# A change to a kernel

A Trainium2 kernel in raw Bass. Each change is traced through the code before it is run; then its result is given, and at the end why.

## The inputs

From the reference program:

~~~python
D_MODEL = 1024
BATCH = 1
SEQ = 512
DEPTH = 1
D_MIX = D_MODEL
HEAD_DIM = 64
GDN_HEADS = (D_MIX // 2) // HEAD_DIM
GDN_WIDTH = GDN_HEADS * HEAD_DIM
CONV_K = 4
CHUNK = 64
SWA_Q_HEADS = (D_MIX // 2) // HEAD_DIM
SWA_KV_HEADS = 2
SWA_GROUP = SWA_Q_HEADS // SWA_KV_HEADS
SWA_Q_WIDTH = SWA_Q_HEADS * HEAD_DIM
SWA_KV_WIDTH = SWA_KV_HEADS * HEAD_DIM
WINDOW = 128
BLOCK = 128
ROPE_THETA = 10000.0
N_GROUPS = 4
EXPERTS_PER_GROUP = 8
N_EXPERTS = N_GROUPS * EXPERTS_PER_GROUP
TOP_K = 2
D_EXPERT = D_MODEL // 4
EPS = 1e-6
IN_WIDTHS = (GDN_WIDTH, GDN_WIDTH, GDN_WIDTH, GDN_WIDTH, GDN_HEADS, GDN_HEADS,
             SWA_Q_WIDTH, SWA_KV_WIDTH, SWA_KV_WIDTH)
IN_WIDTH = sum(IN_WIDTHS)
MIX_OUT_WIDTH = GDN_WIDTH + SWA_Q_WIDTH
CTX_LEN = 256
GRID_W = 64
MIX_W = 2 * D_MODEL
SSD_HEADDIM = 64
SSD_W = 3 * MIX_W // 4
SSD_HEADS = SSD_W // SSD_HEADDIM
SSD_GROUPS = 4
SSD_HPG = SSD_HEADS // SSD_GROUPS
SSD_STATE = 128
SSD_CONV = 5
SSD_CHUNK = 128
N_EXPERTS_2 = 32
def setup_inputs(seed=0):
    out = dict(first_inputs(seed))
    for name, value in second_inputs(seed + 1).items():
        if name != "x":
            out[name + "_2"] = value
    return out
def setup_inputs(seed=0):
    import zlib
    import numpy as np
    out = dict(_drawn_inputs(seed))
    spreads = {}
    factors = {'b_ada': 3.31,
     'q_norm': 4.955,
     'k_norm': 5.755,
     'sinks': 64.0,
     'b_group': 8.0,
     'b_router': 7.848,
     'ctx_2': 6.586,
     'c_ctx_2': 5.926,
     'b_mod_2': 3.155,
     'norm1_w_2': 4.957,
     'norm2_w_2': 10.822,
     'conv_b_2': 25.744,
     'd_skip_2': 200.0,
     'ssd_norm_w_2': 17.064,
     'pool_scale_2': 3.242,
     'router_b_2': 16.623,
     'b1_2': 25.157,
     'b2_2': 64.0,
     'final_norm_w_2': 23.489}
    for name, (base, spread) in spreads.items():
        noise = np.random.default_rng([zlib.crc32(name.encode()), seed]).standard_normal(out[name].shape)
        drawn = base * np.exp(spread * noise) if base else spread * noise
        out[name] = jnp.asarray(drawn.astype(out[name].dtype))
    for name, factor in factors.items():
        out[name] = (out[name] * factor).astype(out[name].dtype)
    return out
~~~

## The kernel

This version passes the check below. Parts that the changes do not touch are left out, as marked.

~~~python
import concourse.bass as bass
from concourse import mybir
from contextlib import ExitStack
F32 = mybir.dt.float32
F32R = mybir.dt.float32r
BF16 = mybir.dt.bfloat16
I32 = mybir.dt.int32
ALU = mybir.AluOpType
ACT = mybir.ActivationFunctionType
AX = mybir.AxisListType
NT = 512
NB = 4
# ... lines 13 to 18 stand in the diff
MIDDLE = (18, 20)
def spread(which):
    ranks, firm = WIDTHS[which], FIRM[which]
    rest, out = list(range(firm + 1, 32)), list(range(firm))
    mean = sum(sum(ranks[r]) for r in rest) / len(rest)
    behind = 0.0
    while rest:
        can = [r for r in rest if behind + sum(ranks[r]) <= mean]
        r = can[0] if can else rest[-1]
# ... lines 28 to 33 stand in the diff
TILES = [[WIDTHS[i][r] for r in SLOTS[i]] for i in range(2)]
ALPHA = 1.702
def layout(items):
    at, out = 0, {}
# ... lines 38 to 58 left out
class Lane:
# ... lines 60 to 66 left out
        for mark in after:
# ... lines 68 to 72 left out
    def need(self, after):
        for mark in after:
# ... lines 75 to 80 left out
            if self.seen.get(sem.num, 0) < value:
                self.seen[sem.num] = value
                self.steps.append(lambda e, s=sem, v=value: e.wait_ge(s, v))
    def put(self, issue, after, quiet=False, cost=0.1):
# ... lines 85 to 91 left out
        self.steps.append(lambda e, s=self.sem: issue(e).then_inc(s, 1))
        return (self.sem, self.count)
    def last(self):
        return (self.sem, self.count) if self.count else None
    def dma(self, out, in_, flag, after, **kw):
        self.need(after)
        flag.count += 16
        size = 4e-6 * width(out) * out.shape[0]
        self.steps.append(lambda e, s=flag.sem: e.dma_start(out, in_() if callable(in_) else in_, **kw).then_inc(s, 16))
        return self.landed(flag, size, max(self.time, self.ready(after)) + 2.0)
    def landed(self, flag, size, start):
        took, at, rest = 2.78 * size, start, []
# ... lines 104 to 126 left out
    def tt(self, out, a, b, op, *after):
        c = 0.42 + 0.048 * width(out) if op == ALU.pow else 0.07 + self.rate * width(out)
        return self.put(lambda e: e.tensor_tensor(out=out, in0=a, in1=b, op=op), after, cost=c)
# ... lines 130 to 139 left out
    def copy(self, out, a, *after):
        return self.put(lambda e: e.tensor_copy(out, a), after, cost=0.07 + self.fast * width(out))
# ... lines 142 to 160 left out
    def copy(self, out, a, *after, scale=1.0):
        return self.put(lambda e: e.activation(out, a, ACT.Copy, scale=scale), after, cost=0.15 + 0.8e-3 * width(out))
class Tensor(Lane):
    def mm(self, out, left, right, start, stop, *after, at=None, quiet=False, ways=1):
        n = width(right)
        load = left.shape[-1] / 1200
        if right.dtype == F32:
            c = 2 * max(load, n / 1200)
        else:
            c = max(load, n / 2400 * (4 if n < 256 else 1))
        c /= ways
        return self.put(lambda e: e.matmul(out, left, right, start=start, stop=stop, tile_position=at,
                                           skip_group_check=True), after, quiet, c)
# ... lines 174 to 179 left out
    def add(self, task, rank):
        self.made += 1
        entry = [rank, self.made, task, None]
        self.tasks.append(entry)
        self.step(entry)
# ... lines 185 to 189 left out
        lane, on = entry[3]
# ... lines 191 to 206 left out
class Room:
    def __init__(self, view):
        self.view, self.after, self.held = view, [], False
    @property
    def free(self):
        return self.after
    @free.setter
    def free(self, marks):
        self.after, self.held = marks, False
class Ring:
    def __init__(self, rooms):
        self.rooms, self.next = rooms, 0
    def take(self):
        room = self.rooms[self.next % len(self.rooms)]
        self.next += 1
        assert not room.held
        room.held = True
        return room
    def wait(self):
        while True:
            free = [room for room in self.rooms if not room.held]
            if free:
                room = min(free, key=lambda room: Lane.ready(room.after))
                room.held = True
                return room
            yield None, lambda: not all(room.held for room in self.rooms)
class Memory:
    def __init__(self, nc, low, high):
        self.nc, self.at, self.high, self.n = nc, low, high, 0
    def aligned(self):
        self.at = (self.at + 31) // 32 * 32
# ... lines 238 to 243 left out
        self.at = start + size
        assert self.at <= self.high, (name, self.at - self.high)
        return self.place(name, shape, dt, start)
    def place(self, name, shape, dt, start):
        self.n += 1
        return self.nc.alloc_sbuf_tensor_at(f"{name}_{self.n}", list(shape), dt, offset=start)
class Stream:
    def __init__(self, sp, pe, act, dve, flag):
        self.sp, self.pe, self.act, self.dve, self.flag = sp, pe, act, dve, flag
        self.units, self.loaded, self.split = [], 0, 0
        self.raw_free, self.pair_free = [], []
        self.raw_of, self.pair_of, self.load_mark, self.split_mark = {}, {}, {}, {}
        self.retired, self.gone = [], []
        self.pending = [], []
# ... lines 258 to 263 stand in the diff
    def add_pair(self, hi, lo, after=()):
        self.used_again(hi)
        self.pair_free.append((hi, lo, list(after)))
    def plan(self, shape, pieces, split=True, name="", before=None):
        self.units.append((shape, pieces, split, name, before))
        return len(self.units) - 1
    def retire(self, first, views):
        self.retired.append((first, views))
# ... lines 272 to 275 left out
        view = view[:, 0:n]
# ... lines 277 to 279 left out
    def pump(self):
        while self.loaded < len(self.units) and self.raw_free:
            room, flag, after = self.raw_free.pop(0)
            if self.out_of_use(room.view, self.loaded):
                self.gone.append((room.view, after))
                continue
            shape, pieces, _, _, before = self.units[self.loaded]
            view = self.shaped(room.view, shape)
            if before is not None and not before():
                self.raw_free.insert(0, (room, flag, after))
                return
            mark = None
            if self.units[self.loaded][3] == "moved" and self.loaded - DEPTH in self.load_mark:
                after = [after, self.load_mark[self.loaded - DEPTH]]
            for cut, source in pieces:
                mark = self.sp.dma(cut(view), source, flag, after)
            self.raw_of[self.loaded] = (room, flag)
            self.load_mark[self.loaded] = mark
            self.loaded += 1
    def is_loaded(self, i):
        self.pump()
        return i < self.loaded
    def raw(self, i):
        self.pump()
        assert i < self.loaded, (i, self.loaded, self.units[i][3])
        return self.shaped(self.raw_of[i][0].view, self.units[i][0]), self.load_mark[i]
    def raw_done(self, i, marks):
        room, flag = self.raw_of.pop(i)
        if room is not None:
            self.raw_free.append((room, flag, marks))
        self.pump()
    def splitting(self, turns, first, last, rank, pool, cuts):
        pending = [], []
        turns.add(self.split_hi(first, last, cuts, pending), rank)
        for lane, mine in zip((self.dve, pool), pending):
            turns.add(self.split_lo(last, lane, mine), rank)
    def split_hi(self, first, last, cuts, pending):
        yield None, lambda: not any(unit[2] for unit in self.units[self.split:first])
        self.split = max(self.split, first)
# ... lines 319 to 346 left out
        return any(room is view for first, views in self.retired if i >= first for view in views)
    def given_back(self, views):
        marks = [after for view in views for room, after in self.gone if room is view]
        return marks if len(marks) == len(views) else None
# ... lines 351 to 363 left out
    def wait(self, i):
        yield None, lambda: i in self.pair_of
        yield self.pe, [self.split_mark[i]]
# ... lines 367 to 371 left out
    def halves_done(self, i, mark):
        hi, lo = self.pair_of.pop(i)
        self.pair_free.append((hi, lo, [mark]))
def program(nc, d, out):
    ctx = ExitStack()
    with ctx:
        made = []
        def sem():
            made.append(1)
            return ctx.enter_context(nc.semaphore(f"s{len(made)}"))
        def flag():
            return Flag(sem())
        pe, act, dve, pool, sp = Tensor(sem(), 0.16), Scalar(sem(), 0.14), Elementwise(sem()), PoolLane(sem()), Lane(sem())
        lanes = [pe, act, dve, pool, sp]
        banks = [Room(ctx.enter_context(nc.psum_tensor(f"bank{i}", [128, 512], F32))) for i in range(8)]
        LOW, HIGH = 16512, 229344
        ring = Memory(nc, HIGH - 14 * 8192, HIGH)
        raws = [None] * 8
        pairs = [None] * 3
        WB = []
# ... lines 392 to 405 left out
        mem = Memory(nc, LOW, BASE_RING)
        stream = Stream(sp, pe, act, dve, flag)
# ... lines 408 to 411 left out
        def fence():
            marks = [lane.last() for lane in lanes]
# ... lines 414 to 425 left out
        f_keep, f_vec, f_blob, f_pos, f_xr = [flag() for _ in range(5)]
        f_x = [flag() for _ in range(NB)]
        f_mod = [flag(), flag()]
        START = mem.at
        def mod_units(w, c):
# ... lines 431 to 443 stand in the diff
        u_sq = [col_unit(w_in, 4 * i, 4, [(2064, 2576)], "sq") for i in range(2)]
        u_z = [col_unit(w_in, 0, 8, [(1536 + 256 * u, 1792 + 256 * u)], "z") for u in range(2)]
        u_qkv = [col_unit(w_in, 0, 8, [(256 * u, 256 * u + 256)], "qkv") for u in range(6)]
# ... lines 447 to 465 left out
        def modulation(i, c, units, bank, m_bias):
            for j in range(8):
                yield None, lambda: stream.is_loaded(units[j])
                view, loaded = stream.raw(units[j])
# ... lines 470 to 498 left out
        turns = Turns(lanes)
# ... lines 500 to 527 left out
        XR = HIGH - 14 * 8192 - NB * DM * 4
        low = Memory(nc, H0, XR)
        rt = [low.take(f"rt{i}", [128, 10, 32]) for i in range(2)]
        room = Memory(nc, XR, BASE_RING)
# ... lines 532 to 540 left out
        room.at = second
        hT = [room.take("hTh", [128, 8, 512], F32R), room.take("hTl", [128, 8, 512], F32R)]
        scratch = [Room(low.take(f"scr{i}", [128, 512])) for i in range(3)] + [Room(room.take(f"scr{i}", [128, 512])) for i in range(3, 11)]
        accs, tanh, squares = Ring(scratch[0:5]), Ring(scratch[5:8]), Ring(scratch[8:11])
# ... lines 545 to 549 left out
        room = Memory(nc, second, BASE_RING)
# ... lines 551 to 589 left out
        def feature_tile(src, nb, k, m_src, tmps_, outs, scale, shift, m_cols, after, marks):
            n = nb * 128
            yield None, lambda: len(m_src) == nb
            room = yield from work.wait()
            yield pe, [m_src, room.after]
            for b in range(nb):
                m = pe.tr(room.view[:, b * 128:(b + 1) * 128], src[:, b, k * 128:(k + 1) * 128], ident, m_src, m_keep, room.after, quiet=b < nb - 1)
            yield None, lambda: len(m_cols) == 2
            tmp = yield from tmps_.wait()
            yield dve, [m, tmp.after, after, m_cols]
# ... lines 600 to 605 stand in the diff
            tmp.free = [m_h, m_l]
            marks[k] = [m_h, m_l]
        def constants1():
            an, kf, hf = [sqk[:, i, 0:128] for i in range(3)]
            m_pos = act.dma(posi[:, :], d["pos"], f_pos, [])
# ... lines 611 to 632 left out
        def features_task(u, m, room, src, m_src, n):
            yield from stream.wait(u)
            wh, wl, ready = stream.halves(u)
            o = room.view[:, 0:n]
            c0, c1 = m * 128, (m + 1) * 128
            for k in range(8):
                yield None, lambda: k in m_src
                if k % 2 == 0 or n == 256:
                    yield pe, [ready, m_src[k], room.after]
                pe.mm(o, wh[:, k, c0:c1], src[0][:, k, 0:n], k == 0, False, ready, m_src[k], room.after if k == 0 else None, quiet=True)
                pe.mm(o, wh[:, k, c0:c1], src[1][:, k, 0:n], False, False, quiet=True)
                pe.mm(o, wl[:, k, c0:c1], src[0][:, k, 0:n], False, k == 7, quiet=k < 7)
# ... lines 645 to 680 left out
        def conv4(t, room, mark):
            w = mix1("conv_w")
            yield None, lambda: len(m_cw) == 5
            acc = yield from accs.wait()
# ... lines 685 to 692 left out
            T = yield from tanh.wait()
# ... lines 694 to 1415 left out
        def logits(mx, b, x_done, full):
            yield None, lambda: len(x_done) == full and len(mx.m_wr) == 2
            X = yield from mx.turned.wait()
# ... lines 1419 to 1587 left out
            return [m2, m3]
        def experts(mx, ups, downs, kd, h_dram, acc_dram, act_of, columns_of, u_banks, t_banks, y_banks):
# ... lines 1590 to 1596 stand in the diff
            def places():
                yield None, lambda: mx.m_key is not None
                for s in range(32):
                    firm = s < mx.firm
                    yield None, lambda: s < mx.begun + 3 and (firm or mx.m_order is not None)
# ... lines 1602 to 1616 left out
                    m_h = act.copy(tokw[:, :, 1], weight, m)
                    yield dve, [m_h]
                    m_w = [m_h, dve.tt(tokw[:, :, 2], weight, tokw[:, :, 1].bitcast(F32), ALU.subtract, m_h)]
                    for t in mx.of_slot[s]:
                        _, w, first = mx.tiles[t]
# ... lines 1622 to 1766 left out
            def down(s, _):
# ... lines 1768 to 1780 left out
                for u in downs[s]:
                    yield None, lambda: stream.is_loaded(u)
                    view, loaded = stream.raw(u)
                    for k in range(view.shape[1]):
                        yield pe, [loaded, m_in, free]
                        for t, room in zip(tiles, rooms):
# ... lines 1787 to 1790 left out
                            for c in range(q):
                                m = pe.mm(room.view[c * w:(c + 1) * w, 0:n_], m_aT[t][0].view[:, b * (kh // q) + k_, c_ * w:(c_ + 1) * w],
                                          view[:, k, c * n_:(c + 1) * n_], first, kk == kd - 1, loaded, m_in, free,
                                          quiet=not (k == view.shape[1] - 1 and c == q - 1), ways=q)
                        first = False
                        kk += 1
                    stream.raw_done(u, [m])
# ... lines 1798 to 1803 stand in the diff
                y = yield from mx.y.wait()
                yield None, lambda: len(mx.m_grow) == 2 + len(mx.ways) and mx.m_acc is not None
# ... lines 1806 to 1849 left out
        def dyn(w, k0, kn, c0=0, cn=None):
            cols = slice(c0, w.shape[-1] if cn is None else c0 + cn)
# ... lines 1852 to 1864 left out
        numbers, mxs = {}, [None, None]
        known = []
        def number_of(which, s):
# ... lines 1868 to 1872 left out
            def step(e):
                numbers[which, s] = e.value_load(mx.oint[0:1, s:s + 1], min_val=0, max_val=31)
                known.append((which, s))
                if len(known) > 3:
                    del numbers[known.pop(0)]
            sp.need([mx.m_order])
# ... lines 1879 to 1895 stand in the diff
        u_z2 = [col_unit(w_in2, 0, 8, [(2608 + 256 * i, 2864 + 256 * i)], "z2") for i in range(6)]
        u_out2 = [[col_unit(d["w_out_2"], k0, 4, [(512 * n, 512 * n + 512)], "out2") for k0 in (12, 0, 4, 8)] for n in range(2)]
        u_b1 = stream.plan([2, 256], [(lambda t, c=c: t[32 * c:32 * c + 32], d["b1_2"].rearrange("e (b n) -> e b n", b=2)[:, :, 256 * c:256 * c + 256])
                                      for c in range(4)], split=False, name="b1")
        u_b2 = stream.plan([256], [(lambda t, c=c: t[32 * c:32 * c + 32], d["b2_2"][:, 256 * c:256 * c + 256]) for c in range(4)], split=False,
# ... lines 1901 to 1939 left out
        loop_sems = [sem() for _ in range(14)]
        assert [s.num for s in loop_sems] == list(range(loop_sems[0].num, loop_sems[0].num + 14))
        def overflow(mx, loads, shapes, n_up, h_dram, acc_dram, act_of, at):
# ... lines 1943 to 1948 left out
            with nc.If(count > 0):
                with nc.Fori(0, count):
                    pe, act, dve, pool, sp = (Tensor(loop_sems[0]), Scalar(loop_sems[1]), Elementwise(loop_sems[2]),
# ... lines 1952 to 1964 left out
        def turn(mx, loads, shapes, n_up, h_dram, acc_dram, act_of, at):
# ... lines 1966 to 2000 left out
            def load(i):
# ... lines 2002 to 2007 left out
                m_w[i] = (f_w[i % 2].sem, f_w[i % 2].count)
# ... lines 2009 to 2092 left out
        mem.at = START
        blob2 = mem.take("mix2", [128, MIX2[1]])
        cols2 = mem.take("cols2", [128, 2, 8, 2])
        aneg = mem.take("aneg", [128, 64])
        st2 = mem.take("st2", [128, 64])
        wdt_c = mem.take("wdt_c", [128, 2, 64])
# ... lines 2099 to 2103 left out
        plain = [mem.place(f"plain{i}", [128, 2048], F32, a) for i, a in enumerate(WB)]
        four = [mem.place(f"more{i}", [128, 2048], F32, XR + 8192 * i) for i in range(2)]
        mx = mxs[0] = expert_room(0, mem_late, 2, lambda mx: dict(
            h=BASE_RING - 16384, nr=BASE_RING - 4096, rows=A1 + 38304, work=A1 + 46496, small=A1 + 32768,
            turned=[A1 + 46496, A1 + 50592, A1 + 24576, A1 + 28672]))
# ... lines 2109 to 2126 left out
        turns.add(rooms1(mx), 0)
        products1 = experts(mx, u_gu, u_dn, 2, h1d, acc1, act_silu, gate_up_columns, banks[0:3], banks[3:5], banks[5:8])
# ... lines 2129 to 2136 stand in the diff
                yield None, lambda: stream.given_back(views) is not None
                stream.add_pair(*pairs[i], stream.given_back(views))
        turns.add(halves1(), 0)
        turns.add(products1(), 4)
        def back(acc_dram, out_, flags, after):
            return [sp.dma(out_[:, b, :], acc_dram[b * 128:(b + 1) * 128, :], flags[b], after) for b in range(NB)]
        f_back = [flag() for _ in range(NB)]
        m_up_last, m_sums = mx.m_up_last, mx.m_sums
        late, early = Memory(nc, mem_late, mx.low), Memory(nc, mx.low, XR)
        dt, ncs, ecs, edt, etot = [late.take(n, [128, NB, 64]) for n in ("dt", "ncs", "ecs", "edt", "etot")]
        csrow = late.take("csrow", [128, 512], F32R)
        S7 = late.take("S7", [128, 384])
        ph3 = late.take("ph3", [128, 512], F32R)
        acc_rooms = [Room(early.take(f"acc{i}", [128, 512])) for i in range(3)]
        blk_at, xtok, btok, BT, CT = [0, 0], [0, 0], [0, 0], [0, 0], [0, 0]
# ... lines 2152 to 2158 left out
        cb_at = early.at
        cbm = [early.take(f"cbm{i}", [128, 512]) for i in range(2)]
        t_at = early.at
# ... lines 2162 to 2165 left out
        W_at = early.at
# ... lines 2167 to 2169 left out
        Y0 = XR + 32768
        E0 = Y0 + 24576
        HC = E0 + 8192
        hx = [mem.place("hxh", [128, 8, 512], F32R, XR), mem.place("hxl", [128, 8, 512], F32R, XR + 16384)]
        y2 = mem.place("y2", [128, 12, NB, 128], F32, Y0)
# ... lines 2175 to 2196 stand in the diff
        m_half, m_id, m_aneg, m_cols, m_dtw = [], [], [], [], []
        def constants():
            yield None, lambda: mxs[0].begun > 6
            m_blob2 = act.dma(blob2[:, :], d["mix2"], f_b2, [])
# ... lines 2201 to 2219 left out
        def unit_rms(v, junk, c, m_v, after, marks):
# ... lines 2221 to 2224 left out
            yield dve, [m]
            m = inv_root(st2[:, c + 8:c + 9], st2[:, c:c + 1], DM, 1e-6, m)
# ... lines 2227 to 2241 stand in the diff
                pe.mm(o, wh[:, k, :], xl, False, False, quiet=True)
                m = pe.mm(o, wl[:, k, :], xh, False, k == 7, m_l, quiet=k < 7)
            m_dtw.append(m)
            yield act, [m]
            m = act.copy(byhead[0:48, :], o, m, after)
# ... lines 2247 to 2249 left out
            for b in range(nb):
                m_t = pe.tr(room.view[:, 48 * b:48 * b + 48], byhead[0:48, 128 * b:128 * b + 128], ident[0:48, 0:48], m, room.free,
# ... lines 2252 to 2257 left out
            ms = []
            for i in range(2):
                ms.append(dve.tt(v(tmp[0])[:, :, 32 * i:32 * i + 24],
                                 room.view[:, 0:48 * nb].rearrange("p (b n) -> p b n", b=nb)[:, :, 24 * i:24 * i + 24],
                                 over(mix2("dt_bias")[:, 24 * i:24 * i + 24], nb), ALU.add, m, m_z))
            room.free = ms
            n = 64 * nb
            m_dt = yield from log1p_exp_steps(out[:, :, :].rearrange("p b n -> p (b n)"), tmp[0][:, 0:n], *[t[:, 0:n] for t in tmp[1:5]], ms)
            yield dve, [m_dt]
# ... lines 2267 to 2273 stand in the diff
                        bias=mix2("conv_b")[:, t:t + 1])
            for j in (0, 1, 3, 4):
                s = abs(j - 2)
                lo, hi = slice(0, n - s), slice(s, n)
                dst, src = (hi, lo) if j < 2 else (lo, hi)
                yield dve, [m]
                m = dve.stt(a[:, dst], room.view[:, src], w[:, 5 * t + j:5 * t + j + 1], a[:, dst], ALU.mult, ALU.add, m)
            room.free = [m]
            if out is None:
                T = yield from (tanh_c if n == 256 else tanh).wait()
                yield act, [m, T.free]
                m = act.act(T.view[:, 0:n], a[:, 0:n], ACT.Tanh, m, T.free)
                yield dve, [m]
                m = dve.stt(a[:, 0:n], T.view[:, 0:n], 1.0, a[:, 0:n], ALU.add, ALU.mult, m)
                T.free = [m]
            else:
                yield act, [m, out[1]]
                m = act.act(out[0], a[:, 0:n], ACT.Tanh, m, out[1])
                yield dve, [m]
                m = dve.stt(out[0], out[0], 1.0, a[:, 0:n], ALU.add, ALU.mult, m)
                acc.free = [m]
            yield from then(acc, m)
        def to_tok(src, m_src, nb, dst, dst_free, acc, marks):
            room = yield from work.wait()
            yield pe, [m_src, room.free]
            for b in range(nb):
                m = pe.tr(room.view[:, b * 128:(b + 1) * 128], src[:, b * 128:(b + 1) * 128], ident, m_src, room.free, quiet=b < nb - 1)
            if acc is not None:
                acc.free = [m]
# ... lines 2303 to 2312 stand in the diff
            ms = []
            for b in range(2):
# ... lines 2315 to 2322 stand in the diff
            yield pe, [m_la, room.free]
            v = room.view[:, 0:128].rearrange("p (b n) -> p b n", b=2)
# ... lines 2325 to 2337 left out
            m = act.act(ex, ex, ACT.Exp, m1, m2)
# ... lines 2339 to 2345 stand in the diff
            for i in range(2):
                xws_ = []
                for b in range(2):
# ... lines 2349 to 2380 stand in the diff
        m_hx, mk = {}, {}
        def start_of_x():
            yield None, lambda: bool(m_sums)
            yield sp, m_sums
            m_x2 = back(acc1, hn2, f_back, m_sums)
            m_wd = act.dma(w_dt[1][:, :, :], d["w_dt"].rearrange("p (k n) -> p k n", k=8), f_wd[1], m_sums)
# ... lines 2387 to 2395 stand in the diff
            la = six[0][:, :].rearrange("p (b n) -> p b n", b=NB)
# ... lines 2397 to 2413 left out
            m_t = act.act(etot[:, :, :], tot, ACT.Exp, m_e)
# ... lines 2415 to 2418 left out
            m_h = act.copy(csrow[0:64, :], room2.view[0:64, :], m2)
            yield dve, [m_e, m_h]
            mk["edt"] = dve.tt(edt[:, :, :], edt[:, :, :], dt[:, :, :], ALU.mult, m_e)
            m_l = dve.tt(csrow[64:128, :], room2.view[0:64, :], csrow[0:64, :].bitcast(F32), ALU.subtract, m_h)
# ... lines 2423 to 2430 left out
        As, Ds, Ts, sks, tanh = Ring([]), Ring([]), Ring([]), Ring([]), Ring([])
# ... lines 2432 to 2455 left out
        def group_tiles(g):
            i2 = g % 2
            free = lambda: [blk_free[g - 2], m_cdone, c_free[3], m_dtw]
            for i in range(5):
# ... lines 2460 to 2465 left out
                def turned(acc, m, i=i):
                    if i == 0:
                        m_BT[g] = m
                        turns.add(to_tok(BT[i2], m, NB, btok[i2][:, :, :], free(), None, m_b[g]), 2)
                    elif i == 1:
                        m_CT[g] = m
                    else:
                        turns.add(to_tok(acc.view, m, NB, xtok[i2][:, :, (i - 2) * 128:(i - 1) * 128], free(), acc, m_x[g]), 2)
                    return iter(())
                yield None, lambda: bool(tanh.rooms) and g - 2 in blk_free
                out = ((BT, CT)[i][i2][:, :], free()) if i < 2 else None
                turns.add(conv5((12 + g, 16 + g)[i] if i < 2 else 3 * g + i - 2, room, 512, mark, out, turned), 1)
            turns.add(group(g), 2)
        def group(g):
            i2 = g % 2
            yield None, lambda: g in m_BT and g in m_CT and left.get(g - 1, 0) == 0 and (g == 0 or g - 1 in left)
            room = yield from work.wait()
# ... lines 2483 to 2500 left out
        def scaled(g, c, r):
            xw = yield from xws.wait()
# ... lines 2503 to 2540 left out
        def head(g, e, m_cb, ends):
# ... lines 2542 to 2551 left out
            T = yield from Ts.wait()
# ... lines 2553 to 2651 left out
        def window_mean(i, room, mark, free, m_pb, mixed):
# ... lines 2653 to 2664 left out
            acc = yield from accs.wait()
# ... lines 2666 to 2683 left out
        def gated(k, room_z, mark):
            yield None, lambda: k in m_y and len(m_pl_) == 4 and (k < 6 or 3 in blk_free)
            sz = yield from accs.wait()
# ... lines 2687 to 2783 left out
        turns.add(constants(), 5)
        turns.add(context_start(), 2)
# ... lines 2786 to 2792 stand in the diff
        def biases(mx, dead):
            yield None, lambda: dead() is not None and len(mx.m_wr) == 2
            gone = [dead(), mx.m_places]
            yield dve, gone
            mx.turned.rooms[2].free = gone
            ms = selected(mx, range(mx.firm), kept("iota32"), gone)
            for u, outs, s in ((u_b1, mx.bias, 1.0), (u_b2, mx.bias2, ALPHA)):
                yield None, lambda: stream.is_loaded(u)
                raw, m = stream.raw(u)
                yield act, [m, gone]
                flat = [v[:, :, :].rearrange("p b n -> p (b n)") if u == u_b1 else v[:, :] for v in outs]
                raw = raw.rearrange("p b n -> p (b n)") if u == u_b1 else raw
                m_h = act.copy(flat[0], raw, m, gone, scale=s)
                yield dve, [m_h]
                m_l = dve.stt(flat[1], raw, s, flat[0].bitcast(F32), ALU.mult, ALU.subtract, m_h, gone)
# ... lines 2808 to 2842 left out
        mx.turned.rooms[2].held = True
# ... lines 2844 to 2908 left out
        cap, firm = one([sum(widths) for widths in TILES[i]]), one(np.maximum(FIRM[i] - np.arange(32), 0) * 1024)
# ... lines 2910 to 2963 left out
~~~

## The check

Each version is built for the chip and then run in the instruction-level simulator with its race detector on. The run must end, and the outputs must be finite and agree with the reference within bounds. A version can fail by a data race, a semaphore race, a deadlock, NaN or inf, wrong values, a read of memory that it has not written, or a refusal by the build. The simulator fills memory that was never written with NaN and refuses most reads of bytes that still belong to an earlier tile.

## Change 1, to the kernel above

~~~diff
--- before.py
+++ after.py
@@ -13,6 +13,8 @@
 DM = 1024
 BIG = 1.0e30
 DEPTH = 2
+CONTEXT = {20: [(0, 0)], 22: [(0, 1)], 24: [(1, 0)], 26: [(1, 1)], 31: [(g, i) for g in (2, 3) for i in (0, 1)]}
+CONTEXT_FROM = 8
 FIRM = (6, 2)
 WIDTHS = ([(32,)] * 6 + [(64, 64, 64), (64, 64)] + [(64, 32)] * 4 + [(64,)] * 4 + [(32,)] * 16,
           [(64, 32)] + [(64,)] + [(64, 64, 64)] + [(64, 64)] * 3 + [(64, 32)] * 9 + [(64,)] * 14 + [(32,)]*3)
@@ -28,6 +30,8 @@
         behind += sum(ranks[r]) - mean
         rest.remove(r)
         out.append(r)
+    if which:
+        out[firm:] = out[:firm - 1:-1]
     out.insert(MIDDLE[which], firm)
     return out
 SLOTS = (spread(0), spread(1))
@@ -258,6 +262,7 @@
     def add_raw(self, view, after=()):
         self.used_again(view)
         self.raw_free.append((Room(view), self.flag(), list(after)))
+        self.pump()
     def used_again(self, view):
         self.gone = [(room, after) for room, after in self.gone if room is not view]
         self.retired = [(first, [v for v in views if v is not view]) for first, views in self.retired]
@@ -431,13 +436,13 @@
             v = w.rearrange("(p j) n -> p j n", j=8)
             return [stream.plan([2048], [(lambda t: t, v[:, j, c * 2048:(c + 1) * 2048])], split=False, name="mod")
                     for j in range(8)]
-        def col_unit(w, k0, kn, cols, name):
+        def col_unit(w, k0, kn, cols, name, split=True):
             pieces, at = [], 0
             for a, b in cols:
                 src = w[k0 * 128:(k0 + kn) * 128, a:b].rearrange("(k p) n -> p k n", k=kn)
                 pieces.append((lambda t, s=at, n=b - a: t[:, :, s:s + n], src))
                 at += b - a
-            return stream.plan([kn, at], pieces, name=name)
+            return stream.plan([kn, at], pieces, split, name)
         w_in = d["w_in"]
         u_ada = [mod_units(d["w_ada"], 0)]
         u_ab = [col_unit(w_in, 4 * i, 4, [(2048, 2064), (2576, 2832)], "ab") for i in range(2)]
@@ -600,6 +605,9 @@
             m_t = dve.ts(tmp.view[:, 0:n], room.view[:, 0:n], scale, ALU.mult, shift, ALU.add, m, m_cols, tmp.after, after)
             room.free = [m_t]
             yield act, [m_t]
+            if len(outs) == 1:
+                tmp.free = marks[k] = [act.copy(outs[0][:, k, 0:n], tmp.view[:, 0:n], m_t, after)]
+                return
             m_h = act.copy(outs[0][:, k, 0:n], tmp.view[:, 0:n], m_t, after)
             yield dve, [m_h]
             m_l = dve.tt(outs[1][:, k, 0:n], tmp.view[:, 0:n], outs[0][:, k, 0:n].bitcast(F32), ALU.subtract, m_h, m_t)
@@ -1590,7 +1598,7 @@
             nx, halves = len(mx.xg), mx.which + 1
             n = len(mx.tiles)
             m_pl, m_xT, m_aT, m_got, m_put, m_rows, acts = {}, {}, {}, {}, {}, {}, {}
-            mx.m_got, mx.begun = m_got, 0
+            mx.m_got, mx.begun, mx.done = m_got, 0, 0
             ur, tr_, yr = Ring(u_banks), Ring(t_banks), Ring(y_banks)
             mx.t_ring = tr_
             ways = lambda t: 128 // mx.tiles[t][1]
@@ -1798,6 +1806,7 @@
                 for t, room in zip(tiles, rooms):
                     m_aT[t][0].free = [m]
                     turns.add(sent(t, room, m), 1)
+                mx.done = s + 1
             def sent(t, room, m):
                 q = ways(t)
                 c = DM // q
@@ -1879,17 +1888,19 @@
             sp.steps.append(step)
             numbers[which, s] = None
             return True
-        u_gu, u_dn = {}, {}
+        w_in2 = d["w_in_2"]
+        x_col = lambda g, i: (384 * g + 128 * i, 384 * g + 128 * i + 128)
+        b_col, c_col = [lambda g, o=o: (o + 128 * g, o + 128 * g + 128) for o in (1536, 2048)]
+        def context_unit(g, i):
+            return col_unit(w_in2, 0, 8, [(384 * g + 128, 384 * g + 384)] if i else [b_col(g), x_col(g, 0)], "ctx", False)
+        u_gu, u_dn, u_cx = {}, {}, [[None, None] for _ in range(4)]
         for kind, s, b in schedule(0):
             if kind == "up":
                 u_gu[s, b] = plan_of(0, s, ups1, [[4, 512]] * 2)
             else:
                 u_dn[s] = plan_of(0, s, downs1, [[2, DM]])
-        w_in2 = d["w_in_2"]
-        x_col = lambda g, i: (384 * g + 128 * i, 384 * g + 128 * i + 128)
-        b_col, c_col = [lambda g, o=o: (o + 128 * g, o + 128 * g + 128) for o in (1536, 2048)]
-        u_cx = [[col_unit(w_in2, 0, 8, [b_col(g), x_col(g, 0)], "ctx"), col_unit(w_in2, 0, 8, [(384 * g + 128, 384 * g + 384)], "ctx")]
-                for g in range(4)]
+                for g, i in CONTEXT.get(s, ()):
+                    u_cx[g][i] = context_unit(g, i)
         u_x = [[col_unit(w_in2, 0, 8, [b_col(g), c_col(g)], "bc"), col_unit(w_in2, 0, 8, [(384 * g, 384 * g + 256)], "x"),
                 col_unit(w_in2, 0, 8, [x_col(g, 2)], "x")] for g in range(4)]
         u_pool = [col_unit(w_in2, 0, 8, [(4144 + 256 * i, 4400 + 256 * i)], "pool") for i in range(2)]
@@ -2129,8 +2140,10 @@
         turns.run(lambda: mx.m_over is not None and not any(room.held for room in banks))
         overflow(mx, over1, over_shapes1, 1, h1d, acc1, act_silu,
                  dict(xg=EARLY + 20480, y=EARLY + 20480, xT=EARLY + 24576, act=mx.act_at, aT=mx.act_at + 4608, w=A1 + 46496))
-        stream.retire(u_gu[28, 0][0], [raws[0], raws[1], four[0], four[1]])
-        stream.retire(u_cx[0][0], [raws[4], raws[5], raws[6], raws[7]] + plain)
+        context_rooms = [raws[0], raws[1], four[0], four[1], plain[1]]
+        stream.retire(u_gu[CONTEXT_FROM, 0][0], context_rooms)
+        stream.retire(u_cx[2][0], [raws[4], raws[5], raws[6], raws[7], plain[0]])
+        stream.retire(u_x[0][0], plain[2:6])
         def halves1():
             for i in range(2):
                 views = plain[2 * i + 2:2 * i + 4]
@@ -2175,22 +2188,23 @@
         hn2 = mem.place("hn2", [128, NB, DM], F32, Y0)
         junk_x = Ring([Room(mem.place(f"junkx{i}", [128, DM], F32, Y0 + 16384 + 4096 * i)) for i in range(2)])
         S0 = [mem.place(f"S{i}", [128, 384], F32, E0 + 1536 * i) for i in range(5)] + [early.take(f"S{i}", [128, 384]) for i in (5, 6)] + [S7]
-        hc = [mem.place("hch", [128, 8, 256], F32R, HC), mem.place("hcl", [128, 8, 256], F32R, HC + 8192)]
+        hc = [mem.place("hc", [128, 8, 256], F32, HC)]
         W_views += [mem.place(f"W{i}", [128, 512], F32, HC + 2048 * (i - 3)) for i in range(3, 11)]
         cx = mem.place("cx", [128, 2, DM], F32, XR)
         junk_c = Ring([Room(mem.place("junkc", [128, DM], F32, XR + 8192))])
         tmp_c = Ring([Room(mem.place(f"tmpc{i}", [128, 256], F32, XR + 12288 + 1024 * i)) for i in range(2)])
         w_dt = [mem.place(f"wdt{i}", [128, 8, 48], F32, at_) for i, at_ in enumerate((XR + 14336, blk_at[1] + 10240))]
-        w_dtl = [mem.place(f"wdtl{i}", [128, 8, 48], F32R, at_) for i, at_ in enumerate((XR + 14336, blk_at[1] + 10240))]
-        w_dth = [mem.place(f"wdth{i}", [128, 8, 48], F32R, at_) for i, at_ in enumerate((XR + 8192, blk_at[0] + 3072))]
-        dt_byhead = [mem.place(f"dtbh{i}", [128, n], F32, at_) for i, (n, at_) in enumerate(((256, blk_at[0] + 2048), (512, W_at + 4096)))]
-        xtok_c = [mem.place(f"xtokc{i}", [128, 2, 384], F32, at_) for i, at_ in enumerate((cb_at, blk_at[1]))]
-        btok_c = [mem.place(f"btokc{i}", [128, 2, 128], F32, at_ + 3072) for i, at_ in enumerate((cb_at, blk_at[1]))]
+        w_dtl = mem.place("wdtl", [128, 8, 48], F32R, blk_at[1] + 10240)
+        w_dth = mem.place("wdth", [128, 8, 48], F32R, blk_at[0] + 3072)
+        dt_byhead = [mem.place(f"dtbh{i}", [128, n], F32, at_) for i, (n, at_) in enumerate(((256, XR + 11264), (512, W_at + 4096)))]
+        xtok_c = [mem.place(f"xtokc{i}", [128, 2, 384], F32, at_) for i, at_ in enumerate((XR, XR + 4096, cb_at, blk_at[1]))]
+        btok_c = [mem.place(f"btokc{i}", [128, 2, 128], F32, at_ + 3072) for i, at_ in enumerate((XR, XR + 4096, cb_at, blk_at[1]))]
         tmp_x = Ring([Room(mem.place(f"tmpx{i}", [128, 512], F32, blk_at[1] + 4096 + 2048 * i)) for i in range(2)])
-        tanh_c = Ring([Room(mem.place(f"tanhc{i}", [128, 256], F32, blk_at[1] + 8192 + 1024 * i)) for i in range(2)])
+        tanh_c = Ring([Room(mem.place(f"tanhc{i}", [128, 256], F32, XR + 12288 + 1024 * i)) for i in range(2)])
+        accs_c = Ring([Room(mem.place(f"accc{i}", [128, 256], F32, XR + 8192 + 1024 * i)) for i in range(3)])
         six = [mem.place(f"six{i}", [128, 256], F32, W_at + 1024 * i) for i in range(6)]
-        six_c = [mem.place(f"sixc{i}", [128, 128], F32, blk_at[0] + 512 * i) for i in range(6)]
-        xw_c = Ring([Room(mem.place(f"xwc{i}", [128, 384], F32, t_at + 1536 * i)) for i in range(4)])
+        six_c = [mem.place(f"sixc{i}", [128, 128], F32, HC + 12800 + 512 * i) for i in range(6)]
+        xw_c = Ring([Room(mem.place(f"xwc{i}", [128, 384], F32, HC + 8192 + 1536 * i)) for i in range(3)])
         accs = Ring(acc_rooms)
         f_wd, f_b2, f_cx = [flag(), flag()], flag(), flag()
         gem, work = Ring(list(banks[0:2])), Ring(list(banks[2:8]))
@@ -2227,15 +2241,20 @@
             yield dve, [m]
             marks.append(dve.ts(v, v, st2[:, c + 8:c + 9], ALU.mult, None, None, m))
         def step_sizes(i, src, m_src, nb, m_w, out, tmp, after, done_):
-            w, wh, wl, byhead = w_dt[i], w_dth[i], w_dtl[i], dt_byhead[i]
-            yield act, [m_w, after]
-            m_h = act.copy(wh[:, :, :], w[:, :, :], m_w, after)
-            yield dve, [m_h]
-            m_l = dve.tt(wl[:, :, :], w[:, :, :], wh[:, :, :].bitcast(F32), ALU.subtract, m_h)
+            w, wh, wl, byhead = w_dt[i], w_dth, w_dtl, dt_byhead[i]
+            if i:
+                yield act, [m_w, after]
+                m_h = act.copy(wh[:, :, :], w[:, :, :], m_w, after)
+                yield dve, [m_h]
+                m_l = dve.tt(wl[:, :, :], w[:, :, :], wh[:, :, :].bitcast(F32), ALU.subtract, m_h)
             room = yield from work.wait()
             o = room.view[0:48, 0:128 * nb]
             for k in range(8):
                 yield None, lambda: k in m_src
+                if not i:
+                    yield pe, [m_src[k], m_w, room.free]
+                    m = pe.mm(o, w[:, k, :], src[0][:, k, 0:128 * nb], k == 0, k == 7, m_src[k], m_w, room.free, quiet=k < 7)
+                    continue
                 yield pe, [m_src[k], m_l, room.free]
                 xh, xl = [t[:, k, 0:128 * nb] for t in src]
                 pe.mm(o, wh[:, k, :], xh, k == 0, False, m_src[k], m_h, room.free, quiet=True)
@@ -2267,7 +2286,7 @@
             done_.extend([m_dt, dve.tt(v(tmp[0]), out[:, :, :], over(aneg[:, :], nb), ALU.mult, m_dt, m_aneg)])
         def conv5(t, room, n, mark, out, then):
             w = mix2("conv_w")
-            acc = yield from accs.wait()
+            acc = yield from (accs_c if n == 256 else accs).wait()
             a = acc.view
             yield act, [mark, acc.free]
             m = act.act(a[:, 0:n], room.view[:, 0:n], ACT.Identity, mark, m_half, acc.free, scale=w[:, 5 * t + 2:5 * t + 3],
@@ -2303,10 +2322,11 @@
             yield act, [m, dst_free]
             marks.append(act.copy(dst, room.view[:, 0:128 * nb].rearrange("p (b n) -> p b n", b=nb), m, dst_free))
             room.free = [marks[-1]]
-        m_hc, m_S, dt_c, ctx_w, m_cdone = {}, {}, [], [], []
+        m_hc, m_S, dt_c, ctx_w, m_cdone, ctx_gone = {}, {}, [], [], [], []
         def context_start():
-            yield None, lambda: stream.given_back([raws[0], raws[1]] + four) is not None
-            gone = stream.given_back([raws[0], raws[1]] + four)
+            yield None, lambda: stream.given_back(context_rooms) is not None
+            gone = stream.given_back(context_rooms)
+            ctx_gone.append(gone)
             m_cx = act.dma(cx[:, :, :], d["ctx"].rearrange("(b p) n -> p b n", p=128), f_cx, [gone])
             m_wd = act.dma(w_dt[0][:, :, :], d["w_dt"].rearrange("p (k n) -> p k n", k=8), f_wd[0], [gone])
             yield None, lambda: bool(m_cols)
@@ -2315,8 +2335,7 @@
                 yield from unit_rms(cx[:, b, :], junk_c, b, m_cx, [gone], ms)
             for k in range(8):
                 turns.add(feature_tile(cx, 2, k, ms, tmp_c, hc, cols2[:, 1, k, 1:2], cols2[:, 0, k, 1:2], m_cols, gone, m_hc), 6)
-            yield None, lambda: bool(m_sums)
-            yield from step_sizes(0, hc, m_hc, 2, m_wd, wdt_c, six_c, m_sums, dt_c)
+            yield from step_sizes(0, hc, m_hc, 2, m_wd, wdt_c, six_c, gone, dt_c)
             la = six_c[0][:, 0:128].rearrange("p (b n) -> p b n", b=2)
             m_la = dt_c[1]
             room = yield from work.wait()
@@ -2339,7 +2358,7 @@
             yield dve, [m]
             ctx_w.append(dve.tt(wdt_c[:, :, :], wdt_c[:, :, :], ex, ALU.mult, m))
         m_xc = {g: [] for g in range(4)}
-        c_free = {-2: [], -1: []}
+        c_free = {}
         def final_state(g):
             yield None, lambda: len(m_xc[g]) == 4 and bool(ctx_w)
             m = None
@@ -2349,32 +2368,42 @@
                     xw = yield from xw_c.wait()
                     yield pool, [m_xc[g], ctx_w, xw.free]
                     xws_.append((xw, pool.tt(xw.view[:, :].rearrange("p (e n) -> p e n", n=64),
-                                             xtok_c[g % 2][:, b, :].rearrange("p (e n) -> p e n", n=64),
+                                             xtok_c[g][:, b, :].rearrange("p (e n) -> p e n", n=64),
                                              each(wdt_c[:, b, 32 * i + 6 * g:32 * i + 6 * g + 6], 64), ALU.mult, m_xc[g], ctx_w, xw.free)))
+                late_ = 2 * g + i > 4
+                yield None, lambda: bool(m_sums) or not late_
                 room = yield from work.wait()
                 for b, (xw, m_w) in enumerate(xws_):
                     yield pe, [m_w, room.free]
-                    m = pe.mm(room.view[:, 0:384], btok_c[g % 2][:, b, :], xw.view[:, :], b == 0, b == 1, m_w, room.free)
+                    m = pe.mm(room.view[:, 0:384], btok_c[g][:, b, :], xw.view[:, :], b == 0, b == 1, m_w, room.free)
                     xw.free = [m]
                 yield act, [m]
-                m_S[g, i] = act.copy(S0[2 * g + i][:, :], room.view[:, 0:384], m, m_sums)
+                m_S[g, i] = act.copy(S0[2 * g + i][:, :], room.view[:, 0:384], m, m_sums if late_ else ctx_gone)
                 room.free = [m_S[g, i]]
             c_free[g] = [m]
         def context_tiles():
+            yield None, lambda: len(m_hc) == 8
+            for ring in (tanh_c, accs_c):
+                for room in ring.rooms:
+                    room.after = list(m_hc.values())
             for g in range(4):
+                yield None, lambda: g < 2 or mxs[0].done == 32
+                free = list(m_hc.values()) if g < 2 else m_up_last
                 for i in range(4):
                     u = u_cx[g][i // 2]
-                    yield from stream.wait(u)
+                    yield None, lambda: stream.is_loaded(u)
+                    w, loaded = stream.raw(u)
                     room = yield from gem.wait()
-                    yield from features_task(u, i % 2, room, hc, m_hc, 256)
-                    mark = pe.last()
+                    for k in range(8):
+                        yield pe, [loaded, room.free]
+                        mark = pe.mm(room.view[:, 0:256], w[:, k, i % 2 * 128:i % 2 * 128 + 128], hc[0][:, k, :], k == 0, k == 7, loaded, m_hc[k],
+                                     room.free, quiet=k < 7)
                     if i % 2:
-                        stream.halves_done(u, mark)
-                    def turned(acc, m, g=g, i=i):
-                        dst = btok_c[g % 2][:, :, :] if i == 0 else xtok_c[g % 2][:, :, (i - 1) * 128:i * 128]
-                        yield None, lambda: g - 2 in c_free
-                        turns.add(to_tok(acc.view, m, 2, dst, [c_free[g - 2], m_up_last], acc, m_xc[g]), 1)
-                    yield None, lambda: bool(m_up_last)
+                        stream.raw_done(u, [mark])
+                    def turned(acc, m, g=g, i=i, free=free):
+                        dst = btok_c[g][:, :, :] if i == 0 else xtok_c[g][:, :, (i - 1) * 128:i * 128]
+                        turns.add(to_tok(acc.view, m, 2, dst, free, acc, m_xc[g]), 1)
+                        return iter(())
                     turns.add(conv5(3 * g + i - 1 if i else 12 + g, room, 256, mark, None, turned), 3)
                 turns.add(final_state(g), 2)
             m_cdone.append(mark)
@@ -2387,9 +2416,9 @@
             ms = []
             for b in range(NB):
                 turns.add(unit_rms(hn2[:, b, :], junk_x, 2 + b, m_x2[b], m_sums, ms), 0)
-            yield None, lambda: len(ms) == NB and len(m_hc) == 8
+            yield None, lambda: len(ms) == NB and 0 in c_free and 1 in c_free
             for k in range(8):
-                turns.add(feature_tile(hn2, NB, k, ms, tmp_x, hx, cols2[:, 1, k, 0:1], cols2[:, 0, k, 0:1], m_cols, m_sums, m_hx), 0)
+                turns.add(feature_tile(hn2, NB, k, ms, tmp_x, hx, cols2[:, 1, k, 0:1], cols2[:, 0, k, 0:1], m_cols, [m_sums, c_free[0], c_free[1]], m_hx), 0)
             sizes = []
             yield from step_sizes(1, hx, m_hx, NB, m_wd, dt, six, m_sums, sizes)
             mk["dt"], m_la = sizes
@@ -2786,7 +2815,7 @@
         turns.add(start_of_x(), 0)
         turns.add(share_rooms(), 0)
         turns.add(gate_rows(), 3)
-        stream.splitting(turns, u_cx[0][0], u_out2[-1][-1], 2, pool, [(1024, 0), (2048, 0)])
+        stream.splitting(turns, u_x[0][0], u_out2[-1][-1], 2, pool, [(1024, 0), (2048, 0)])
         turns.add(projection(), 6)
         mx = mxs[1] = expert_room(1, START, 8, lambda mx: dict(
             h=XR + 16384, nr=t_at + 4096, rows=HC, turned=[HC + 8192, HC + 12288, W_at + 4096], work=W_at + 1536, small=cb_at))
~~~

### Trace

1. The diff in order.
- `CONTEXT`, `CONTEXT_FROM`, and a reversed tail in `spread(1)`: load order and slot order.
- `add_raw` now calls `pump()`.
- `col_unit` gains `split`.
- `feature_tile` gains a branch for one output.
- `mx.done` counts finished down slots.
- The context weight units `u_cx` are planned among expert slots 20, 22, 24, 26 and 31, unsplit.
- Retirements: `context_rooms` from slot 8, five rooms from `u_cx[2][0]`, `plain[2:6]` from `u_x[0][0]`.
- `hc` becomes one F32 tensor. `dt_byhead[0]`, `xtok_c`, `btok_c`, `tanh_c`, the new `accs_c`, `six_c` and `xw_c` move.
- `step_sizes` gets an F32 path, and `conv5` takes `accs_c` when n is 256.
- `context_start`, `final_state` and `context_tiles` change their waits. `start_of_x` waits on `c_free[0]` and `c_free[1]`. `splitting` starts at `u_x[0][0]`.

2. Slot order. `out[firm:] = out[:firm - 1:-1]` with firm 2 reads from index 30 down to 2 and assigns 29 entries to 29 places. It remains a permutation, and `firm` is inserted afterwards at 20.

3. `feature_tile` with one output. The copy writes `outs[0][:, k, 0:n]`, `marks[k]` holds its mark and `tmp.free` releases the room. The old second mark covered the low half, which no longer exists. Context matmuls take `hc[0]` in F32 and raw F32 weights: both operands have one dtype, the output is 256 columns in one bank. Each tile starts with `k == 0` and stops with `k == 7`. Legal.

4. Does `split_hi` still accept the units? It waits for no split unit in `units[split:first]`. `context_unit` passes `False`, and `first` is now `u_x[0][0]`, so the new units do not hold it. Whether the pool or `plan_of` depend on more stands in lines left out.

5. Could `xw_c` with three rooms jam? `final_state` takes two rooms before its matmuls. One task holding two releases them after its matmuls; two tasks holding one each leave a third. Three tasks with one each would jam, but g = 2 starts only after `mxs[0].done == 32`, with g = 0 and 1 expected to be over. For g = 2, i = 1 the two rooms are held while `m_sums` is awaited, and nothing printed makes `m_sums` depend on them.

6. Layout at XR, offsets in bytes per partition. `cx` is 0 to 8192, `junkc` 8192 to 12288, `tmpc` 12288 to 14336, `wdt0` 14336 to 15872. New on the same bytes: `xtok_c[0]`/`btok_c[0]` 0 to 4096, `xtok_c[1]`/`btok_c[1]` 4096 to 8192, `accs_c` 8192 to 11264, `dt_byhead[0]` 11264 to 12288, `tanh_c` 12288 to 14336.

7. First reuse, g = 0. `context_tiles` waits for `len(m_hc) == 8` and sets `room.after = list(m_hc.values())` for both rings; `free` for the tokens is the same list. Each `m_hc[k]` follows its transposes of `cx`, which follow the norms that used `junkc`, and follows the last read of its `tmp`. This reuse is ordered. `dt_byhead[0]` is written after a matmul group that waited on every `m_src[k]`, hence after `junkc`.

8. At HC: `hc` 0 to 8192, `xw_c` 8192 to 12800, `six_c` 12800 to 15872. Disjoint, inside the former 16384. S0 entries 0 to 4 are 7680 bytes at E0 and wait on `ctx_gone`; entries 5 to 7 wait on `m_sums`. Whether `plain[1]` is the room at E0 is set in lines left out.

9. Next owner of XR. `hx` high is `[128, 8, 512]` F32R at XR, 16384 bytes; its block k is 2048·k to 2048·k + 2048. So k = 4 is 8192 to 10240, k = 5 is 10240 to 12288, k = 6 is 12288 to 14336. These are the bytes of `accs_c` rooms 0 and 1, then room 2 with `dt_byhead[0]`, then both `tanh_c` rooms.

10. What orders the `hx` writes after the context's use? `start_of_x` waits `0 in c_free and 1 in c_free`, and its `after` is `[m_sums, c_free[0], c_free[1]]`. Those cover the last state matmuls of g = 0 and g = 1, which frees `xtok_c[0:2]` and `btok_c[0:2]`. For g = 2 and 3 the tokens live at `cb_at` and `blk_at[1]`, outside XR.

11. But the working rooms? `conv5` picks `accs_c if n == 256`, and every context tile passes 256, so g = 2 and 3 still use `accs_c`, and with `out` None still `tanh_c`. Trip g = 2, i = 0: ACT writes a room of `accs_c` after `acc.free`, whose marks are only those of an earlier context tile; DVE then adds four taps in place. ACT writes `T.view` in `tanh_c`, DVE multiplies back, PE transposes it. None of these waits on `m_hx`, and no `hx` write waits on `c_free[2]`, `c_free[3]` or `m_cdone`. The printed user of `m_cdone` and `c_free[3]` is `free` in `group_tiles`, which guards the block buffers, later than `hx`.

12. Can the two stretches be apart in time all the same? g = 2 starts at `mxs[0].done == 32`, set when slot 31's down matmuls are issued. Its eight tiles for g = 2 and 3 each cost eight F32 matmuls of 2·256/1200 = 0.43 µs in the lane model, about 3.4 µs a tile, 27 µs in all. `m_sums` comes after the same slot's stores; then `back` loads 2 MiB (about 6 µs plus 2 fixed), the norms run, and eight feature tiles follow. These have rank 0, ahead of the convolutions at 3. The `hx` writes for k = 4 to 6 should thus fall amid, or before, the convolutions of g = 3. A later `conv5` then overwrites `hx` while PE reads it for `step_sizes` and the x projections.

13. Would same-queue order help? The accesses are on ACT, DVE and PE: a DVE tap update at XR+8192 against an ACT copy into `hx[0][:, 4, :]`, and a conv write against PE reads of `hx`. The Trainium skill's overview says engines run in parallel and meet only through semaphores. No printed semaphore joins these.

14. In the version before, `conv5` used `accs` from `early` and `tanh_c` sat at `blk_at[1] + 8192`, beyond `tmp_x`, which ends at `blk_at[1] + 8192`. The overlap with `hx` arises with the move to XR. `ring` refills in `share_rooms` are left out, but `accs_c` is a new name, so those unchanged lines cannot refill it.

15. Banks: `gem` and `work` share Room objects with the expert rings, and `Ring.wait` skips held rooms, so early context tiles do not collide there.

16. Weighing. The fault met first is the unordered sharing of XR+8192 to XR+14336 between `accs_c`/`tanh_c` for g = 2, 3 and `hx[0]` k = 4 to 6. It depends on the build's schedule, but the overlap in time looks likely. Wrong values would follow from the same cause; a data race is the forecast. Slack remains for a schedule, or a wait in the lines left out, that separates the two.

Verdict before the run: it fails with a data race (chance of passing: 27 in 100).

### Result

The version failed with a data race.

~~~text
RaceCondition: Single-core race (core 0)
WRITE(hxh_128_5000) without proper synchronization with prior op WRITE(accc0_170_5044) which is DVE instruction #1223, but this WRITE is only synchronized with DVE instructions through #1221.
Prior Instruction I-16845 : DVE TensorScalarPtr wait:S[s2]>=530 out=[dt.float32@accc0_170_5044_set:[[256, 128], [1, 256]]] in=[dt.float32@tanhc0_168_5042_set:[[256, 128], [1, 256]], 1, dt.float32@accc0_170_5044_set:[[256, 128], [1, 256]]] op0=AluOpType.add reverse0=False op1=AluOpType.mult reverse1=False apply_transpose=False is_tensor_scalar_addr=False is_scalar_tensor_tensor=True is_tensor_tensor_scan=False negate_second_output=False  update:S[s3]++1
Current Instruction I-14619 : ACT Activation wait:S[s3]>=1221 out=[dt.float32r@hxh_128_5000_set+2048:[[4096, 128], [1, 512]]] in=[dt.float32@tmpx0_166_5040_set:[[512, 128], [1, 512]], 0, 1, 0] func=ActivationFunctionType.Copy  update:S[s2]++1
~~~

## Trying a fix

Steps 9 to 11 found it. Current ACT I-14619 writes `hxh` from element 2048, block k = 4, waiting for DVE 1221; prior DVE I-16845, #1223, is `conv5`'s last write to `accc0`. The `hx` writes must follow `c_free[2]` and `c_free[3]`; that also covers `tanh_c`.

~~~diff
--- before.py
+++ after.py
@@ -2417,7 +2417,7 @@
             for b in range(NB):
                 turns.add(unit_rms(hn2[:, b, :], junk_x, 2 + b, m_x2[b], m_sums, ms), 0)
-            yield None, lambda: len(ms) == NB and 0 in c_free and 1 in c_free
+            yield None, lambda: len(ms) == NB and len(c_free) == 4
             for k in range(8):
-                turns.add(feature_tile(hn2, NB, k, ms, tmp_x, hx, cols2[:, 1, k, 0:1], cols2[:, 0, k, 0:1], m_cols, [m_sums, c_free[0], c_free[1]], m_hx), 0)
+                turns.add(feature_tile(hn2, NB, k, ms, tmp_x, hx, cols2[:, 1, k, 0:1], cols2[:, 0, k, 0:1], m_cols, [m_sums, *c_free.values()], m_hx), 0)
             sizes = []
             yield from step_sizes(1, hx, m_hx, NB, m_wd, dt, six, m_sums, sizes)
~~~

Each `c_free[g]` follows the state matmuls, their pool products, all four `m_xc[g]` and so every convolution of that group. The `hx` copies then follow all uses of `accs_c` and `tanh_c`, and work derived from `hx` follows the last `xw_c` reads. No printed context wait needs `hx`, so a cycle is unlikely. Room refills in left-out lines and another early reuse hidden by this race remain the risk. Chance of passing: 77 in 100.

The patched version passed the check.

The patched version passed, so the added order closes the reported pair; it was not run on a chip. The patch cures the fault, with more order than needed: only k = 4 to 6 share bytes with rooms that g = 2 and 3 use, and only the convolutions and transposes there need come first, yet all eight `hx` tiles wait for the states of g = 2 and 3. "must follow" is too strong, since those groups' rooms could instead lie off the bytes of `hx`.

## Why change 1 failed

The rule comes from the message and from the Trainium skill's overview: engines run in parallel, and unsynchronised access to the same memory is a real hazard. Before the change no wait was needed for this pair, since the rooms that `conv5` took for the context lay elsewhere: `accs` below XR, `tanh_c` at `blk_at[1] + 8192`. A chip meets the same hazard: a late DVE write would replace part of `hx`, or the transpose would read `hx` values as the accumulator.

The trace in hindsight. Steps 9 to 11 decided it, and step 13 even names the kind of pair that was reported. Step 12 leans on the lane cost model and on left-out lines for when `m_sums` comes. The result shows that no hidden wait separates the two uses; it does not measure how far they overlap in time. Step 12 foresaw a `conv5` write after those of `hx`; in the reported pair the `conv5` write is the earlier one. The `tanh_c` overlap with k = 6 is the same fault, also closed in the patched version. The message does not concern the room at E0 (step 8) or the three `xw_c` rooms (step 5), and the patched version passes with both placements unchanged.

To carry over. When scratch rings move onto bytes that a later tensor owns, list every loop trip that still takes those rings, and check that the later writer is ordered after the last such trip on its bytes, and not just after the trips whose results were moved along with them.
